# A change to a kernel

A Trainium2 kernel in Tile. Each change is traced through the code before it is run; then its result is given, and at the end why.

## The inputs

From the reference program:

~~~python
D_MODEL = 1024
BATCH = 1
SEQ = 512
DEPTH = 1
N_META = 16
D_MIX = D_MODEL
LRU_WIDTH = D_MIX // 2
LRU_HEADS = 8
LRU_HEAD_DIM = LRU_WIDTH // LRU_HEADS
RG_LRU_C = 8.0
CONV_WIDTH = 4
CONV_LEFT = 2
FOURIER_WIDTH = D_MIX - LRU_WIDTH
FOURIER_GROUPS = 8
FOURIER_GROUP_DIM = FOURIER_WIDTH // FOURIER_GROUPS
D_IN_PROJ = 2 * LRU_WIDTH + FOURIER_WIDTH
D_FF = 2816
EPS = 1e-6
kernel_name = "hybrid_rglru_fnet_macaron_encoder"
~~~

The reference program's inputs, by name, type and shape:

~~~text
x: float32 [1, 512, 1024]
meta_tokens: float32 [16, 1024]
norm_ffn1: float32 [1, 1024]
w_ffn1_in: float32 [1, 1024, 5632]
w_ffn1_out: float32 [1, 2816, 1024]
norm_mix: float32 [1, 1024]
w_in: float32 [1, 1024, 1536]
conv_w: float32 [1, 4, 512]
conv_b: float32 [1, 512]
lru_wa_fwd: float32 [1, 8, 64, 64]
lru_ba_fwd: float32 [1, 512]
lru_wx_fwd: float32 [1, 8, 64, 64]
lru_bx_fwd: float32 [1, 512]
lru_lambda_fwd: float32 [1, 512]
lru_wa_bwd: float32 [1, 8, 64, 64]
lru_ba_bwd: float32 [1, 512]
lru_wx_bwd: float32 [1, 8, 64, 64]
lru_bx_bwd: float32 [1, 512]
lru_lambda_bwd: float32 [1, 512]
fourier_w: float32 [1, 8, 64, 64]
fourier_b: float32 [1, 512]
norm_lru_out: float32 [1, 512]
norm_fourier_out: float32 [1, 512]
w_out: float32 [1, 1024, 1024]
norm_ffn2: float32 [1, 1024]
w_ffn2_in: float32 [1, 1024, 5632]
w_ffn2_out: float32 [1, 2816, 1024]
norm_final: float32 [1024]
~~~

## The kernel

This version passes the check below.

~~~python
from contextlib import ExitStack
import numpy as np
import concourse.bass as bass
import concourse.tile as tile
from concourse import mybir
from concourse._compat import with_exitstack
F32 = mybir.dt.float32
F32R = mybir.dt.float32r
AF = mybir.ActivationFunctionType
ALU = mybir.AluOpType
P = 128
D = 1024
SEQ = 512
META = 16
T = SEQ + META
HT = T // 2
ND = D // P
DFF = 2816
NF = DFF // P
CHUNKS1 = [(0, 8), (8, 16), (16, 22)]
CHUNKS2 = [(0, 6), (6, 12), (12, 18), (18, 22)]
GROUPS = [(0, 256), (256, 512)]
WOUT = [(0, 0), (0, 1), (0, 2), (1, 0), (1, 1), (0, 3), (1, 2), (1, 3)]
WARM = 10
NL = 4
GD = 64
TT = 88
EPS = 1e-6
VECS = [("g1", 8), ("gm", 8), ("g2", 8), ("gf", 8), ("gl", 4), ("g4", 4), ("fb", 4),
        ("cw", 16), ("cb", 4), ("ba0", 4), ("bx0", 4), ("ba1", 4), ("bx1", 4), ("lam", 8)]
VOFF = {}
_o = 0
for _n, _w in VECS:
    VOFF[_n] = _o
    _o += _w
NV = _o
LOOK = 3
@with_exitstack
def encoder_layer(ctx: ExitStack, tc: tile.TileContext, xT, vecs, w1i, w1o, wm, wg, wo, w2i, w2o,
                  fw, dd, dft, out):
    nc = tc.nc
    const = ctx.enter_context(tc.tile_pool(name="const", bufs=1))
    wraw = ctx.enter_context(tc.tile_pool(name="wraw", bufs=6))
    wsp = ctx.enter_context(tc.tile_pool(name="wsp", bufs=LOOK + 1))
    xs = ctx.enter_context(tc.tile_pool(name="xs", bufs=1))
    tmp = ctx.enter_context(tc.tile_pool(name="tmp", bufs=2))
    psum = ctx.enter_context(tc.tile_pool(name="psum", bufs=4, space=bass.MemoryType.PSUM))
    def slot(name="ps"):
        return psum.tile([P, 2, 512], F32, tag="ps", name=name)
    jobs = []
    def ffn_steps(chunks, swap):
        steps = [(c, out_) for c in chunks for out_ in (False, True)]
        if swap:
            steps[-3], steps[-2] = steps[-2], steps[-3]
        return steps
    STEPS1, STEPS2 = ffn_steps(CHUNKS1, False), ffn_steps(CHUNKS2, True)
    def ffn_jobs(wi, wo_, steps):
        for (f0, f1), out_ in steps:
            if out_:
                for d in range(ND):
                    jobs.append((wo_[d][:, f0:f1, :], P, f1 - f0, P, 8))
            else:
                for j in range(f0, f1):
                    for b in range(2):
                        jobs.append((wi[j, b], P, 8, P, 2 if len(jobs) < 3 else 8))
    ffn_jobs(w1i, w1o, STEPS1)
    for m in range(4):
        jobs.append((wm[m], P, 8, P, 8))
    for c in range(NL):
        jobs.append((wg[c], P, 4, P, 8))
        jobs.append((wm[8 + c], P, 8, P, 8))
    for m in range(4):
        jobs.append((wm[4 + m], P, 8, P, 8))
    for b in range(4):
        jobs.append((dft[b], TT, 3, HT, 8))
    for half, dp in WOUT:
        jobs.append((wo[half, dp], P, 8, P, 8))
    ffn_jobs(w2i, w2o, STEPS2)
    ready = {}
    state = {"load": 0, "next": 0, "use": 0}
    raws = {}
    def load(i):
        src, p, n, m, per = jobs[i]
        raw = wraw.tile([P, 1024], F32, tag="raw", name="raw")
        raws[i] = raw
        for k in range(0, n, per):
            e = min(n, k + per)
            yield nc.sync.dma_start(raw[:p, k * m: e * m].rearrange("p (n m) -> p n m", m=m), src[:, k:e, :])
    def prep(i, dest=None):
        src, p, n, m, per = jobs[i]
        if i not in raws:
            for _ in load(i):
                pass
        raw = raws.pop(i)
        if dest is None:
            hi = wsp.tile([P, 1024], F32R, tag="whi", name="whi")
            lo = wsp.tile([P, 1024], F32R, tag="wlo", name="wlo")
        else:
            hi, lo = dest(i)
        for k in range(0, n, per):
            s = slice(k * m, min(n, k + per) * m)
            nc.scalar.activation(hi[:p, s], raw[:p, s], AF.Copy)
            nc.vector.tensor_tensor(lo[:p, s], raw[:p, s], hi[:p, s].bitcast(F32), op=ALU.subtract)
            yield
        ready[i] = (hi[:p, : n * m].rearrange("p (n m) -> p n m", m=m),
                    lo[:p, : n * m].rearrange("p (n m) -> p n m", m=m))
    def block(dest=None):
        i = state["use"]
        state["use"] += 1
        while state["next"] < min(len(jobs), i + LOOK + 1):
            for _ in prep(state["next"], dest):
                pass
            state["next"] += 1
        return ready.pop(i)
    def mm3(outs, wh, wl, xh, xl, first, last):
        for i, o in enumerate(outs):
            nc.tensor.matmul(o, wh, xh[i], start=first, stop=False)
        for i, o in enumerate(outs):
            nc.tensor.matmul(o, wh, xl[i], start=False, stop=False)
        for i, o in enumerate(outs):
            nc.tensor.matmul(o, wl, xh[i], start=False, stop=last)
    def halves(t, n):
        return [t[:, :n]] if n <= 512 else [t[:, : n // 2], t[:, n // 2: n]]
    def psv(ps, n):
        return [ps[:, 0, :n]] if n <= 512 else [ps[:, 0, : n // 2], ps[:, 1, : n // 2]]
    def psall(ps, n):
        return ps[:, 0, :n] if n <= 512 else ps[:, :, : n // 2]
    def like(t, n):
        return t[:, :n] if n <= 512 else t[:, :n].rearrange("p (a b) -> p a b", a=2)
    ones = const.tile([P, P], F32, name="ones")
    nc.vector.memset(ones, 1.0)
    epsc = const.tile([P, 1], F32, name="epsc")
    nc.vector.memset(epsc, EPS)
    V = const.tile([P, NV], F32, name="V")
    nc.sync.dma_start(V, vecs)
    def vec(name, i=0):
        return V[:, VOFF[name] + i: VOFF[name] + i + 1]
    hall = xs.tile([P, ND, T], F32, tag="h", name="hall")
    h = [hall[:, d, :] for d in range(ND)]
    loads = [load(i) for i in range(3)]
    for d in range(0, ND, 2):
        nc.sync.dma_start(h[d], xT[d])
        for g in loads:
            next(g)
        nc.sync.dma_start(h[d + 1], xT[d + 1])
    warm = slot("warm")
    for _ in range(WARM):
        nc.tensor.matmul(warm[:, 0, :P], ones, ones, start=True, stop=True)
    def split_to(hi, lo, src, scale=None):
        if scale is None:
            nc.scalar.activation(hi, src, AF.Copy)
            nc.vector.tensor_tensor(lo, src, hi.bitcast(F32), op=ALU.subtract)
        else:
            nc.scalar.activation(hi, src, AF.Copy, scale=scale)
            nc.vector.scalar_tensor_tensor(lo, src, scale, hi.bitcast(F32), op0=ALU.mult, op1=ALU.subtract)
    def gained(g, t0, n, d):
        xh = xs.tile([P, T], F32R, tag=f"xh{d}", name=f"xh{d}")
        xl = xs.tile([P, T], F32R, tag=f"xl{d}", name=f"xl{d}")
        split_to(xh[:, :n], xl[:, :n], h[d][:, t0:t0 + n], vec(g, d))
        return xh, xl
    def add_square(ss, src, n, first):
        if first:
            nc.scalar.activation(ss[:, :n], src, AF.Square)
        else:
            sq = tmp.tile([P, T], F32, tag="sq", name="sq")
            nc.scalar.activation(sq[:, :n], src, AF.Square)
            nc.vector.tensor_tensor(ss[:, :n], ss[:, :n], sq[:, :n], op=ALU.add)
    def rstd_of(ss, n, width, name):
        ps = slot("psn")
        for o, x in zip(psv(ps, n), halves(ss, n)):
            nc.tensor.matmul(o, ones, x, start=True, stop=True)
        r = tmp.tile([P, T], F32, tag="rstd", name=name)
        nc.scalar.activation(like(r, n), psall(ps, n), AF.Sqrt, scale=1.0 / width, bias=epsc)
        nc.vector.reciprocal(r[:, :n], r[:, :n])
        return r
    def new_ss():
        return tmp.tile([P, T], F32, tag="ss", name="ss")
    def ffn(X, ss, t0, n, steps, on_done, tail, lead=None):
        st = {"R": ss} if lead else {}
        with tc.tile_pool(name="ffn", bufs=10) as fp, tc.tile_pool(name="ffnt", bufs=2) as ft:
            def gate_up(pg, pu):
                R = st["R"]
                g = ft.tile([P, T], F32, tag="g", name="g")
                u = ft.tile([P, T], F32, tag="u", name="u")
                nc.vector.tensor_tensor(like(g, n), psall(pg, n), like(R, n), op=ALU.mult)
                nc.scalar.activation(g[:, :n], g[:, :n], AF.Silu)
                nc.vector.tensor_tensor(like(u, n), psall(pu, n), like(R, n), op=ALU.mult)
                nc.vector.tensor_tensor(u[:, :n], u[:, :n], g[:, :n], op=ALU.mult)
                ah = fp.tile([P, T], F32R, tag="ah", name="ah")
                al = fp.tile([P, T], F32R, tag="al", name="al")
                split_to(ah[:, :n], al[:, :n], u[:, :n])
                return ah, al
            def project(ps):
                wh, wl = block()
                for k in range(ND):
                    mm3(psv(ps, n), wh[:, k], wl[:, k], halves(X[k][0], n), halves(X[k][1], n), k == 0, k == ND - 1)
            acts = {}
            for (f0, f1), out_ in steps:
                if not out_:
                    for j in range(f0, f1):
                        if lead is not None and j < 2:
                            ps = lead[:2] if j == 0 else [lead[2], slot("pu")]
                            if j == 1:
                                project(ps[1])
                            acts[j] = gate_up(ps[0], ps[1])
                            continue
                        pg, pu = slot("pg"), slot("pu")
                        project(pg)
                        if "R" not in st:
                            st["R"] = rstd_of(ss, n, D, "r")
                        project(pu)
                        acts[j] = gate_up(pg, pu)
                elif f1 == NF and tail is not None:
                    tail([acts[j] for j in range(f0, f1)], ft)
                else:
                    for d in range(ND):
                        ps = slot("po")
                        wh, wl = block()
                        for k in range(f1 - f0):
                            ah, al = acts[f0 + k]
                            mm3(psv(ps, n), wh[:, k], wl[:, k], halves(ah, n), halves(al, n), k == 0, k == f1 - f0 - 1)
                        hl = like(h[d][:, t0:t0 + n], n)
                        nc.vector.scalar_tensor_tensor(hl, psall(ps, n), 0.5, hl, op0=ALU.mult, op1=ALU.add)
                        if f1 == NF:
                            on_done(d)
    X = []
    lead = [slot(f"lead{i}") for i in range(3)]
    preps = [prep(i) for i in range(3)]
    ss = new_ss()
    for d in range(ND):
        X.append(gained("g1", 0, T, d))
        if d % 2 == 0:
            for g in preps:
                next(g)
        if d > 0:
            add_square(ss, h[d - 1], T, d == 1)
    add_square(ss, h[ND - 1], T, False)
    for g in preps:
        next(g, None)
    state["next"] = state["use"] = 3
    W3 = [ready.pop(i) for i in range(3)]
    for k in range(ND):
        if k == ND - 1:
            R = rstd_of(ss, T, D, "r1")
        for i in range(3):
            mm3(psv(lead[i], T), W3[i][0][:, k], W3[i][1][:, k], halves(X[k][0], T), halves(X[k][1], T),
                k == 0, k == ND - 1)
    ss = new_ss()
    XM = []
    def done1(d):
        XM.append(gained("gm", 0, T, d))
        add_square(ss, h[d], T, d == 0)
    ffn(X, R, 0, T, STEPS1, done1, None, lead)
    wfc = wraw.tile([P, 1024], F32, tag="raw", name="wfc")[:, :NL * P]
    nc.sync.dma_start(wfc.rearrange("p (c m) -> p c m", m=P), fw)
    ddc = wraw.tile([P, 1024], F32, tag="raw", name="ddc")[:, :2 * P]
    nc.sync.dma_start(ddc.rearrange("p (c m) -> p c m", m=P), dd)
    sp8 = const.tile([P, 8], F32, name="sp8")
    nsp8 = const.tile([P, 8], F32, name="nsp8")
    lam = V[:, VOFF["lam"]: VOFF["lam"] + 8]
    z = const.tile([P, 8], F32, name="z")
    q = const.tile([P, 8], F32, name="q")
    s2 = const.tile([P, 8], F32, name="s2")
    nc.vector.tensor_scalar(sp8, lam, -1.0, 0.0, op0=ALU.mult, op1=ALU.max)
    nc.vector.scalar_tensor_tensor(z, lam, -1.0, lam, op0=ALU.mult, op1=ALU.min)
    nc.scalar.activation(z, z, AF.Exp)
    nc.vector.tensor_scalar(q, z, 2.0, None, op0=ALU.add)
    nc.vector.reciprocal(q, q)
    nc.vector.tensor_tensor(z, z, q, op=ALU.mult)
    nc.vector.tensor_tensor(s2, z, z, op=ALU.mult)
    nc.vector.tensor_scalar(q, s2, 1.0 / 17.0, None, op0=ALU.mult)
    for k in range(15, 1, -2):
        nc.vector.scalar_tensor_tensor(q, q, 1.0 / k, s2, op0=ALU.add, op1=ALU.mult)
    nc.vector.scalar_tensor_tensor(q, q, 1.0, z, op0=ALU.add, op1=ALU.mult)
    nc.vector.scalar_tensor_tensor(sp8, q, 2.0, sp8, op0=ALU.mult, op1=ALU.add)
    nc.vector.tensor_scalar(nsp8, sp8, -8.0, None, op0=ALU.mult)
    nc.vector.tensor_scalar(sp8, sp8, 8.0, None, op0=ALU.mult)
    pqh = const.tile([P, NL, 2 * P], F32R, name="pqh")
    pql = const.tile([P, NL, 2 * P], F32R, name="pql")
    ps = slot("pspq")
    psf = ps.rearrange("p a (b m) -> p (a b) m", m=2 * P)
    for c in range(NL):
        for b in range(2):
            nc.tensor.matmul(psf[:, c, b * P:(b + 1) * P], ddc[:, b * P:(b + 1) * P], wfc[:, c * P:(c + 1) * P],
                             start=True, stop=True)
    split_to(pqh, pql, psf)
    X2 = []
    ss2 = new_ss()
    with tc.tile_pool(name="mx", bufs=1) as mx, tc.tile_pool(name="mt", bufs=2) as mt:
        def wt(name, dtype=F32):
            return mx.tile([P, T], dtype, tag="w", bufs=23, name=name)
        def project():
            ps = slot("pm")
            wh, wl = block()
            for k in range(ND):
                mm3(psv(ps, T), wh[:, k], wl[:, k], halves(XM[k][0], T), halves(XM[k][1], T), k == 0, k == ND - 1)
            return ps
        xc = []
        for c in range(NL):
            ps = project()
            if c == 0:
                R = rstd_of(ss, T, D, "rm")
            xp = mt.tile([P, T + 4], F32, tag="t", bufs=3, name="xp")
            nc.vector.memset(xp[:, 0:2], 0.0)
            nc.vector.memset(xp[:, T + 2:T + 4], 0.0)
            nc.vector.tensor_tensor(xp[:, 2:T + 2].rearrange("p (a b) -> p a b", a=2), psall(ps, T), like(R, T), op=ALU.mult)
            y = wt(f"xc{c}")
            nc.scalar.activation(y, xp[:, 0:T], AF.Identity, scale=vec("cw", 0 + c), bias=vec("cb", c))
            for k in range(1, 4):
                nc.vector.scalar_tensor_tensor(y, xp[:, k:k + T], vec("cw", 4 * k + c), y, op0=ALU.mult, op1=ALU.add)
            xc.append(y)
        hs = []
        vv = []
        for pair in range(2):
            lru = []
            for c in (2 * pair, 2 * pair + 1):
                xch = mt.tile([P, T], F32R, tag="xch", name="xch")
                xcl = mt.tile([P, T], F32R, tag="xcl", name="xcl")
                split_to(xch, xcl, xc[c])
                wh, wl = block()
                gates = []
                for b in range(4):
                    ps = slot("pgate")
                    mm3(psv(ps, T), wh[:, b], wl[:, b], halves(xch, T), halves(xcl, T), True, True)
                    gt = wt(f"gt{b}")
                    nc.scalar.activation(like(gt, T), psall(ps, T), AF.Sigmoid, bias=vec(("ba0", "bx0", "ba1", "bx1")[b], c))
                    gates.append(gt)
                lru += [(c, 0, gates[0], gates[1]), (c, 1, gates[2], gates[3])]
                ps = project()
                v = mt.tile([P, T], F32, tag="t", bufs=3, name="v")
                nc.vector.tensor_tensor(like(v, T), psall(ps, T), like(R, T), op=ALU.mult)
                sd = mt.tile([P, 2, HT], F32, tag="t", bufs=3, name="sd")
                nc.vector.tensor_tensor(sd[:, 0], v[:, :HT], v[:, HT:], op=ALU.add)
                nc.vector.tensor_tensor(sd[:, 1], v[:, :HT], v[:, HT:], op=ALU.subtract)
                sdh = mx.tile([P, 2, HT], F32R, tag=f"sdh{c}", name=f"sdh{c}")
                sdl = mx.tile([P, 2, HT], F32R, tag=f"sdl{c}", name=f"sdl{c}")
                split_to(sdh, sdl, sd)
                vv.append((sdh, sdl))
            aa = []
            for c, dr, r, i in lru:
                a = wt("a")
                nc.scalar.activation(a, r, AF.Exp, scale=nsp8[:, 4 * dr + c: 4 * dr + c + 1])
                nc.scalar.activation(r, r, AF.Tanh, scale=sp8[:, 4 * dr + c: 4 * dr + c + 1])
                sq = mt.tile([P, T], F32, tag="t", bufs=3, name="sqa")
                nc.scalar.activation(sq, a, AF.Square)
                nc.vector.scalar_tensor_tensor(r, sq, 1.0, r, op0=ALU.add, op1=ALU.mult)
                nc.vector.tensor_tensor(i, i, xc[c], op=ALU.mult)
                aa.append(a)
            for (c, dr, r, i), a in zip(lru, aa):
                nc.scalar.activation(r, r, AF.Sqrt)
                nc.vector.tensor_tensor(i, i, r, op=ALU.mult)
                if dr == 0:
                    nc.vector.tensor_tensor_scan(r, a, i, 0.0, op0=ALU.mult, op1=ALU.add)
                else:
                    nc.vector.tensor_tensor_scan(r[:, ::-1], a[:, ::-1], i[:, ::-1], 0.0, op0=ALU.mult, op1=ALU.add)
            for e in range(2):
                f, b = lru[2 * e][2], lru[2 * e + 1][2]
                nc.vector.tensor_tensor(f[:, META:T], f[:, META:T], b[:, META:T], op=ALU.add)
                hs.append(f[:, META:T])
        gate = []
        for c in range(NL):
            ps = project()
            gt = wt(f"gate{c}")
            nc.vector.tensor_tensor(like(gt, T), psall(ps, T), like(R, T), op=ALU.mult)
            gate.append(gt)
        for gt in gate:
            nc.scalar.activation(gt, gt, AF.Gelu_apprx_tanh)
        def normed(y, g, r, part):
            parts = []
            for c in range(NL):
                yh, yl = part(c, "h"), part(c, "l")
                nc.vector.scalar_tensor_tensor(y[c], y[c], vec(g, c), r[:, :SEQ], op0=ALU.mult, op1=ALU.mult)
                split_to(yh[:, :SEQ], yl[:, :SEQ], y[c])
                parts.append((yh, yl))
            return parts
        yf = [wt(f"yf{c}") for c in range(NL)]
        tabs = {}
        def features(s):
            par, t3 = divmod(s, 3)
            ps = slot("pA")
            pf = ps.rearrange("p a (b m) -> p (a b) m", m=2 * P)
            for c in range(NL):
                lh = vv[c][0][:, par, t3 * TT:(t3 + 1) * TT]
                ll = vv[c][1][:, par, t3 * TT:(t3 + 1) * TT]
                mm3([pf[:TT, c, :]], lh, ll, [pqh[:, c, :]], [pql[:, c, :]], True, True)
            at = []
            for e in range(2):
                i = 2 * (s % 3) + e
                ah = xs.tile([P, 2, 2 * P], F32R, tag=f"xh{i}", name="ah")
                al = xs.tile([P, 2, 2 * P], F32R, tag=f"xl{i}", name="al")
                split_to(ah[:TT], al[:TT], pf[:TT, 2 * e:2 * e + 2])
                at += [(ah[:TT, i], al[:TT, i]) for i in range(2)]
            return at
        def tokens(s, A, py):
            par, t3 = divmod(s, 3)
            for c in range(NL):
                for b, (xh, xl) in enumerate(tabs[par]):
                    cols = slice(b * P, (b + 1) * P)
                    mm3([py[c // 2][:, c % 2, :HT]], A[c][0][:, cols], A[c][1][:, cols], [xh[:, t3]], [xl[:, t3]],
                        t3 == 0 and b == 0, t3 == 2 and b == 1)
                if t3 == 2:
                    yv = yf[c].rearrange("f (j q) -> f j q", q=2)[:, :, par]
                    nc.scalar.activation(yv, py[c // 2][:, c % 2, :HT], AF.Identity, bias=vec("fb", c))
        ssl = new_ss()
        A = features(0)
        for s in range(6):
            A_next = features(s + 1) if s < 5 else None
            if s % 3 == 0:
                tabs[s // 3] = [block(), block()]
                py = [slot("py0"), slot("py1")]
            tokens(s, A, py)
            A = A_next
            if s == 2:
                for c in range(NL):
                    nc.vector.tensor_tensor(hs[c], hs[c], gate[c][:, META:T], op=ALU.mult)
                    add_square(ssl, hs[c], SEQ, c == 0)
            if s == 4:
                rl = rstd_of(ssl, SEQ, NL * P, "rl")
        yl4 = normed(hs, "gl", rl, lambda c, p: wt("yl4", F32R))
        ssf = new_ss()
        for c in range(NL):
            add_square(ssf, yf[c][:, META:T], SEQ, c == 0)
        acc = {}
        for step, (half, dp) in enumerate(WOUT):
            wh, wl = block()
            if step == 1:
                rf = rstd_of(ssf, SEQ, NL * P, "rf")
                yf4 = normed([y[:, META:T] for y in yf], "g4", rf,
                             lambda c, p: mx.tile([P, T], F32R, tag=f"sd{p}{c}", name="yf4"))
            if dp not in acc:
                acc[dp] = slot("pw")
            for e in range(2):
                d = 2 * dp + e
                for k, (yh, yl) in enumerate(yf4 if half else yl4):
                    mm3([acc[dp][:, e, :]], wh[:, e * 4 + k], wl[:, e * 4 + k], [yh[:, :SEQ]], [yl[:, :SEQ]],
                        half == 0 and k == 0, half == 1 and k == NL - 1)
                if half:
                    nc.vector.tensor_tensor(h[d][:, META:T], acc[dp][:, e, :], h[d][:, META:T], op=ALU.add)
                    X2.append(gained("g2", META, SEQ, d))
                    add_square(ss2, h[d][:, META:T], SEQ, d == 0)
    def tail(acts, ft):
        def late(i):
            d = i - (len(jobs) - ND)
            return (xs.tile([P, T], F32R, tag=f"xh{d}", name="tailh"), xs.tile([P, T], F32R, tag=f"xl{d}", name="taill"))
        blocks = [block(late) for _ in range(ND)]
        nt = len(acts)
        def out_group(t0, t1):
            n = t1 - t0
            total = tmp.tile([P, 2, 256], F32, tag="ss", name="total")
            for dp in range(ND // 2):
                ps = slot("pt")
                for e in range(2):
                    wh, wl = blocks[2 * dp + e]
                    for k, (ah, al) in enumerate(acts):
                        mm3([ps[:, e, :n]], wh[:, k], wl[:, k], [ah[:, t0:t1]], [al[:, t0:t1]], k == 0, k == nt - 1)
                hv = hall[:, 2 * dp:2 * dp + 2, META + t0:META + t1]
                nc.vector.scalar_tensor_tensor(hv, ps[:, :, :n], 0.5, hv, op0=ALU.mult, op1=ALU.add)
                if dp == 0:
                    nc.scalar.activation(total[:, :, :n], hv, AF.Square)
                else:
                    sq = tmp.tile([P, 2, 256], F32, tag="sq", name="sq")
                    nc.scalar.activation(sq[:, :, :n], hv, AF.Square)
                    nc.vector.tensor_tensor(total[:, :, :n], total[:, :, :n], sq[:, :, :n], op=ALU.add)
                yield total
        def finish(t0, t1, total):
            n = t1 - t0
            ps = slot("pss")
            for e in range(2):
                nc.tensor.matmul(ps[:, 0, :n], ones, total[:, e, :n], start=e == 0, stop=e == 1)
            r = tmp.tile([P, T], F32, tag="rstd", name="r3")
            nc.scalar.activation(r[:, :n], ps[:, 0, :n], AF.Sqrt, scale=1.0 / D, bias=epsc)
            nc.vector.reciprocal(r[:, :n], r[:, :n])
            for d0 in range(0, ND, 2):
                o = ft.tile([P, 2, 256], F32, tag="o", bufs=4, name="o")
                for d in range(d0, d0 + 2):
                    nc.vector.scalar_tensor_tensor(o[:, d - d0, :n], h[d][:, META + t0:META + t1], vec("gf", d), r[:, :n],
                                                   op0=ALU.mult, op1=ALU.mult)
                nc.sync.dma_start(out[d0:d0 + 2, :, t0:t1].rearrange("d p t -> p d t"), o[:, :, :n])
        pending = None
        for t0, t1 in GROUPS:
            for i, total in enumerate(out_group(t0, t1)):
                if i == 0 and pending:
                    finish(*pending)
            pending = (t0, t1, total)
        finish(*pending)
    ffn(X2, ss2, META, SEQ, STEPS2, None, tail)
def _constants():
    i = np.arange(GD)
    ang = 2.0 * np.pi * (np.outer(i, i) % GD) / GD
    dd = np.zeros((P, 2, P), np.float32)
    for g in range(2):
        s = slice(g * GD, (g + 1) * GD)
        dd[s, 0, s] = np.cos(ang)
        dd[s, 1, s] = np.sin(ang)
    sc = 1.0 / np.sqrt(T * GD)
    t = np.arange(HT)
    dft = np.zeros((4, TT, 3, HT), np.float32)
    for par in range(2):
        ang = 2.0 * np.pi * (np.outer(t, 2 * t + par) % T) / T
        for b, m in enumerate((np.cos(ang) * sc, -np.sin(ang) * sc)):
            dft[2 * par + b] = m.reshape(3, TT, HT).transpose(1, 0, 2)
    return dd, dft
def _cols(v):
    return v.reshape(-1, P).T
def _layout(i):
    c = np.ascontiguousarray
    a = {}
    a["xT"] = c(np.concatenate([i["meta_tokens"], i["x"][0]], axis=0).T.reshape(ND, P, T))
    v = {
        "g1": i["norm_ffn1"][0], "gm": i["norm_mix"][0], "g2": i["norm_ffn2"][0], "gf": i["norm_final"],
        "gl": i["norm_lru_out"][0], "g4": i["norm_fourier_out"][0], "fb": i["fourier_b"][0],
        "cw": i["conv_w"][0].reshape(-1), "cb": i["conv_b"][0],
        "ba0": i["lru_ba_fwd"][0], "bx0": i["lru_bx_fwd"][0], "ba1": i["lru_ba_bwd"][0], "bx1": i["lru_bx_bwd"][0],
        "lam": np.concatenate([i["lru_lambda_fwd"][0], i["lru_lambda_bwd"][0]]),
    }
    a["vecs"] = c(np.concatenate([_cols(v[n]) for n, _ in VECS], axis=1))
    for n, k in (("w1i", "w_ffn1_in"), ("w2i", "w_ffn2_in")):
        a[n] = c(i[k][0].reshape(ND, P, 2, NF, P).transpose(3, 2, 1, 0, 4))
    for n, k in (("w1o", "w_ffn1_out"), ("w2o", "w_ffn2_out")):
        a[n] = c(i[k][0].reshape(NF, P, ND, P).transpose(2, 1, 0, 3))
    a["wm"] = c(i["w_in"][0].reshape(ND, P, 12, P).transpose(2, 1, 0, 3))
    wg = np.zeros((NL, P, 4, P), np.float32)
    for b, k in enumerate(("lru_wa_fwd", "lru_wx_fwd", "lru_wa_bwd", "lru_wx_bwd")):
        for hd in range(8):
            s = slice((hd % 2) * GD, (hd % 2 + 1) * GD)
            wg[hd // 2, s, b, s] = i[k][0, hd]
    a["wg"] = wg
    a["wo"] = c(i["w_out"][0].reshape(2, 4, P, 4, 2, P).transpose(0, 3, 2, 4, 1, 5).reshape(2, 4, P, 8, P))
    fw = np.zeros((P, NL, P), np.float32)
    for g in range(8):
        s = slice((g % 2) * GD, (g % 2 + 1) * GD)
        fw[s, g // 2, s] = i["fourier_w"][0, g]
    a["fw"] = fw
    a["dd"], a["dft"] = _constants()
    return a
_ORDER = ["xT", "vecs", "w1i", "w1o", "wm", "wg", "wo", "w2i", "w2o", "fw", "dd", "dft"]
def kernel(**inputs):
    import concourse.bacc as bacc
    from concourse.bass_utils import run_bass_kernel_spmd as run
    nc = bacc.Bacc("TRN2", target_bir_lowering=False, num_devices=1)
    data = _layout({k: np.asarray(v) for k, v in inputs.items()})
    arrays, args = {}, []
    for name in _ORDER:
        a = data[name]
        arrays[f"in_{name}"] = a
        args.append(nc.dram_tensor(f"in_{name}", a.shape, mybir.dt.from_np(a.dtype), kind="ExternalInput").ap())
    args.append(nc.dram_tensor("out_0", (ND, P, SEQ), F32, kind="ExternalOutput").ap())
    with tile.TileContext(nc) as tc:
        encoder_layer(tc, *args)
    r = run(nc, [arrays], core_ids=[0])
    got = r.results[0]["out_0"]
    return np.ascontiguousarray(got.reshape(D, SEQ).T)[None]
~~~

## The check

Each version is built for the chip and then run in the instruction-level simulator with its race detector on. The run must end, and the outputs must be finite and agree with the reference within bounds. A version can fail by a data race, a semaphore race, a deadlock, NaN or inf, wrong values, a read of memory that it has not written, or a refusal by the build. The simulator fills memory that was never written with NaN and refuses most reads of bytes that still belong to an earlier tile. Tile gives a tile its slot at its first write; tiles of one tag take their slots in the order in which the code first writes them, while other ready work may be reordered; a deadlock over slots is found when the kernel is built.

## Change 1, to the kernel above

~~~diff
--- before.py
+++ after.py
@@ -40,7 +40,7 @@
                   fw, dd, dft, out):
     nc = tc.nc
     const = ctx.enter_context(tc.tile_pool(name="const", bufs=1))
-    wraw = ctx.enter_context(tc.tile_pool(name="wraw", bufs=6))
+    wraw = ctx.enter_context(tc.tile_pool(name="wraw", bufs=5))
     wsp = ctx.enter_context(tc.tile_pool(name="wsp", bufs=LOOK + 1))
     xs = ctx.enter_context(tc.tile_pool(name="xs", bufs=1))
     tmp = ctx.enter_context(tc.tile_pool(name="tmp", bufs=2))
@@ -288,7 +288,7 @@
     ss2 = new_ss()
     with tc.tile_pool(name="mx", bufs=1) as mx, tc.tile_pool(name="mt", bufs=2) as mt:
         def wt(name, dtype=F32):
-            return mx.tile([P, T], dtype, tag="w", bufs=23, name=name)
+            return mx.tile([P, T], dtype, tag="w", bufs=25, name=name)
         def project():
             ps = slot("pm")
             wh, wl = block()
@@ -309,52 +309,55 @@
             for k in range(1, 4):
                 nc.vector.scalar_tensor_tensor(y, xp[:, k:k + T], vec("cw", 4 * k + c), y, op0=ALU.mult, op1=ALU.add)
             xc.append(y)
-        hs = []
         vv = []
-        for pair in range(2):
-            lru = []
-            for c in (2 * pair, 2 * pair + 1):
-                xch = mt.tile([P, T], F32R, tag="xch", name="xch")
-                xcl = mt.tile([P, T], F32R, tag="xcl", name="xcl")
-                split_to(xch, xcl, xc[c])
-                wh, wl = block()
-                gates = []
-                for b in range(4):
-                    ps = slot("pgate")
-                    mm3(psv(ps, T), wh[:, b], wl[:, b], halves(xch, T), halves(xcl, T), True, True)
-                    gt = wt(f"gt{b}")
-                    nc.scalar.activation(like(gt, T), psall(ps, T), AF.Sigmoid, bias=vec(("ba0", "bx0", "ba1", "bx1")[b], c))
-                    gates.append(gt)
-                lru += [(c, 0, gates[0], gates[1]), (c, 1, gates[2], gates[3])]
-                ps = project()
-                v = mt.tile([P, T], F32, tag="t", bufs=3, name="v")
-                nc.vector.tensor_tensor(like(v, T), psall(ps, T), like(R, T), op=ALU.mult)
-                sd = mt.tile([P, 2, HT], F32, tag="t", bufs=3, name="sd")
-                nc.vector.tensor_tensor(sd[:, 0], v[:, :HT], v[:, HT:], op=ALU.add)
-                nc.vector.tensor_tensor(sd[:, 1], v[:, :HT], v[:, HT:], op=ALU.subtract)
-                sdh = mx.tile([P, 2, HT], F32R, tag=f"sdh{c}", name=f"sdh{c}")
-                sdl = mx.tile([P, 2, HT], F32R, tag=f"sdl{c}", name=f"sdl{c}")
-                split_to(sdh, sdl, sd)
-                vv.append((sdh, sdl))
+        lru = []
+        for c in range(NL):
+            xch = mt.tile([P, T], F32R, tag="xch", name="xch")
+            xcl = mt.tile([P, T], F32R, tag="xcl", name="xcl")
+            split_to(xch, xcl, xc[c])
+            wh, wl = block()
+            gates = []
+            for b in range(4):
+                ps = slot("pgate")
+                mm3(psv(ps, T), wh[:, b], wl[:, b], halves(xch, T), halves(xcl, T), True, True)
+                gt = wt(f"gt{b}")
+                nc.scalar.activation(like(gt, T), psall(ps, T), AF.Sigmoid, bias=vec(("ba0", "bx0", "ba1", "bx1")[b], c))
+                if b % 2 == 1:
+                    nc.vector.tensor_tensor(gt, gt, xc[c], op=ALU.mult)
+                gates.append(gt)
+            lru += [(c, 0, gates[0], gates[1]), (c, 1, gates[2], gates[3])]
+            ps = project()
+            v = mt.tile([P, T], F32, tag="t", bufs=3, name="v")
+            nc.vector.tensor_tensor(like(v, T), psall(ps, T), like(R, T), op=ALU.mult)
+            sd = mt.tile([P, 2, HT], F32, tag="t", bufs=3, name="sd")
+            nc.vector.tensor_tensor(sd[:, 0], v[:, :HT], v[:, HT:], op=ALU.add)
+            nc.vector.tensor_tensor(sd[:, 1], v[:, :HT], v[:, HT:], op=ALU.subtract)
+            sdh = mx.tile([P, 2, HT], F32R, tag=f"sdh{c}", name=f"sdh{c}")
+            sdl = mx.tile([P, 2, HT], F32R, tag=f"sdl{c}", name=f"sdl{c}")
+            split_to(sdh, sdl, sd)
+            vv.append((sdh, sdl))
+        def decays(part):
             aa = []
-            for c, dr, r, i in lru:
+            for c, dr, r, i in part:
                 a = wt("a")
                 nc.scalar.activation(a, r, AF.Exp, scale=nsp8[:, 4 * dr + c: 4 * dr + c + 1])
                 nc.scalar.activation(r, r, AF.Tanh, scale=sp8[:, 4 * dr + c: 4 * dr + c + 1])
                 sq = mt.tile([P, T], F32, tag="t", bufs=3, name="sqa")
                 nc.scalar.activation(sq, a, AF.Square)
                 nc.vector.scalar_tensor_tensor(r, sq, 1.0, r, op0=ALU.add, op1=ALU.mult)
-                nc.vector.tensor_tensor(i, i, xc[c], op=ALU.mult)
                 aa.append(a)
-            for (c, dr, r, i), a in zip(lru, aa):
+            return aa
+        hs = []
+        def scans(part, aa):
+            for (c, dr, r, i), a in zip(part, aa):
                 nc.scalar.activation(r, r, AF.Sqrt)
                 nc.vector.tensor_tensor(i, i, r, op=ALU.mult)
                 if dr == 0:
                     nc.vector.tensor_tensor_scan(r, a, i, 0.0, op0=ALU.mult, op1=ALU.add)
                 else:
                     nc.vector.tensor_tensor_scan(r[:, ::-1], a[:, ::-1], i[:, ::-1], 0.0, op0=ALU.mult, op1=ALU.add)
-            for e in range(2):
-                f, b = lru[2 * e][2], lru[2 * e + 1][2]
+            for e in range(len(part) // 2):
+                f, b = part[2 * e][2], part[2 * e + 1][2]
                 nc.vector.tensor_tensor(f[:, META:T], f[:, META:T], b[:, META:T], op=ALU.add)
                 hs.append(f[:, META:T])
         gate = []
@@ -363,6 +366,11 @@
             gt = wt(f"gate{c}")
             nc.vector.tensor_tensor(like(gt, T), psall(ps, T), like(R, T), op=ALU.mult)
             gate.append(gt)
+            part = lru[:4] if c < 2 else lru[4:]
+            if c % 2 == 0:
+                aa = decays(part)
+            else:
+                scans(part, aa)
         for gt in gate:
             nc.scalar.activation(gt, gt, AF.Gelu_apprx_tanh)
         def normed(y, g, r, part):
@@ -410,11 +418,11 @@
                 py = [slot("py0"), slot("py1")]
             tokens(s, A, py)
             A = A_next
-            if s == 2:
+            if s == 0:
                 for c in range(NL):
                     nc.vector.tensor_tensor(hs[c], hs[c], gate[c][:, META:T], op=ALU.mult)
                     add_square(ssl, hs[c], SEQ, c == 0)
-            if s == 4:
+            if s == 2:
                 rl = rstd_of(ssl, SEQ, NL * P, "rl")
         yl4 = normed(hs, "gl", rl, lambda c, p: wt("yl4", F32R))
         ssf = new_ss()
@@ -545,7 +553,7 @@
         arrays[f"in_{name}"] = a
         args.append(nc.dram_tensor(f"in_{name}", a.shape, mybir.dt.from_np(a.dtype), kind="ExternalInput").ap())
     args.append(nc.dram_tensor("out_0", (ND, P, SEQ), F32, kind="ExternalOutput").ap())
-    with tile.TileContext(nc) as tc:
+    with tile.TileContext(nc, linearize=True) as tc:
         encoder_layer(tc, *args)
     r = run(nc, [arrays], core_ids=[0])
     got = r.results[0]["out_0"]
~~~

### Trace

1. The hunks, in order.
 - `wraw` goes from 6 to 5 buffers (tag `raw`, 4096 B each).
 - `wt` goes from 23 to 25 buffers (tag `w`, 2112 B each).
 - The pair loop becomes one loop over c = 0..3. `i * xc[c]` moves to just after its sigmoid. The decay and scan code become `decays(part)` and `scans(part, aa)`.
 - The gate loop calls `decays` at c = 0, 2 and `scans` at c = 1, 3.
 - The `hs * gate` products move from s == 2 to s == 0, and `rl` moves from s == 4 to s == 2.
 - `TileContext(nc)` becomes `TileContext(nc, linearize=True)`.

2. Space during the mixer, in bytes per partition.
 - const: 512 + 32 + 352 + 160 + 8192 = 9248.
 - wraw: 20480. wsp: 4·2·4096 = 32768.
 - xs: 16896 + 16·2112 = 50688. tmp: 6·2112 = 12672.
 - mx: 25·2112 + 8·2112 = 69696.
 - mt: 4·2112 + 3·2144 = 14880.
 - The sum is 210432. The Trainium skill's SBUF page gives about 208 KiB usable, or 212992. The growth is 2·2112 − 4096 = 128, so it fits with about 2,400 to spare.

3. Do five `raw` slots suffice? `prep` loads a raw and reads it to the end within its own call. Only the opening three loads live together. `wfc` and `ddc` hold two until the `psf` matmuls, before the next `block()`. At most three are held at once, so this closes.

4. Tag `w`, run by hand.
 - Four `xc` and 16 `gt` make 20. Each `xc[c]` is last read by the moved multiply at b = 3 of its own c.
 - gate0 makes 21 and the four `a` of the first part make 25. With the `xc` released, 21 are live.
 - gate1 takes a freed slot, giving 22. `scans(lru[:4])` then releases four `a`, four `i` and two backward `r`.
 - gate2 and four more `a` reach 17 live. gate3 makes 18.
 - Later, 4 `hs`, 4 `yf` and 8 `yl4` make 16.
 - Slots come from a free pool, so the long-lived `hs` do not block a ring. No shortage arises.

5. Does the recurrence keep its values? `gates[1]` and `gates[3]` are the input gates, matching `b % 2 == 1`. They are multiplied by `xc[c]` once; the old multiply is gone. `r` still goes through exp, tanh, `(sq + 1) * r` and sqrt before `i * r` and the scan. `part` is `lru[:4]` for c = 0, 1 and `lru[4:]` for c = 2, 3, and `aa` comes from the preceding trip. `range(len(part) // 2)` is 2, so `hs` ends as channels 0..3. Values are unchanged, and the operands are SBUF float32 on VectorE and ScalarE as before.

6. Is any moved read early? At s == 0 `hs` holds four entries and every `gate[c]` has been through the gelu. `ssl` is complete before `rl` at s == 2, and `rl` is read only after the loop. This closes.

7. PSUM has four two-bank slots. At s == 0 `features(1)` takes a `pA` and then py0 and py1 are written; the first `pA` was released by its splits. At s == 2 two `py` are held, plus `pA` for `features(3)`, and `psn` makes four. `rstd` has two slots: `R` ends with the gate projections, so `rl` finds one. WOUT holds acc0, acc1, acc2 at most, with `rf`'s `psn` taken while only acc0 and acc1 are live. This closes.

8. The last hunk: which places depend on work being reordered past an instruction that waits for a slot? By its name `linearize=True` keeps instructions in the order of the code; the definition is not printed. Every place that asks for a slot before its holder's last read must then be found.

9. The ordinary weight stream first. `block()` for job i preps through i + 3, with wsp at `LOOK + 1` = 4. Prep i + 3 takes the slot of i − 1, whose matmuls already stand earlier in the code. The opening three jobs are also read before `block()` for job 3. In order, this works.

10. Now `tabs[s // 3] = [block(), block()]`. Call the first table job i (`dft[0]`). The last gate projection used i − 1 and prepped through i + 2.
 - The first `block()` preps i + 3, taking the slot of i − 1. `whi` slots hold i, i + 1, i + 2, i + 3: all four.
 - The second `block()` returns i + 1, but first its `while` runs to `min(len(jobs), i + 1 + 4)`, so it preps i + 4 (`wo[0, 0]`). Its `nc.scalar.activation(hi..., AF.Copy)` is the first write of a fifth `whi`.
 - Job i is last read in `tokens` at s == 2, through `xh[:, t3]`, and job i + 1 likewise. Jobs i + 2 and i + 3 are read from s == 3. All of these reads stand after that write in the code.
 So the write waits for a release whose readers come later.

11. How does the printed kernel live with this? Without the flag, other ready work may be reordered: the copy of i + 4 is held back while `tokens(0)` to `tokens(2)` are issued, after which slot i is free. The only order fixed within tag `whi` is that of first writes, which this respects. The same occurs at s == 3, where `tabs[1]` preps i + 6 while i + 2 is held.

12. With program order enforced, `tokens(0)` may not pass the copy of i + 4. That copy needs one of four slots whose holders' last reads are behind it, which is a cycle. Neither `LOOK`, `wsp` nor the `tabs` line was altered to remove it.

13. The tail: the block before it leaves three last-chunk tables in wsp, and the other five go through `late` into `xh{d}`/`xl{d}`, whose X2 readers stand earlier. No second cycle appears.

14. The reordered arithmetic, the slot counts and the space all close. What remains is the linearized order meeting `[block(), block()]`, which asks for five `whi` tiles from four slots. It does not depend on timing, and the build finds it before any value is computed. The one doubt is the flag's exact meaning. The forecast is a slot deadlock at build.

Verdict before the run: it deadlocks (chance of passing: 30 in 100).

### Result

The version deadlocked.

~~~text
DeadlockException: Deadlock detected!
Tile whi_5277 (needed by I-5279, InstActivation from kernel.py::102) is waiting for a slot of tag 'whi' (without tag= or offset=, a tile's tag is its name) of pool 'wsp' (bufs=4); all of that tag's slots are held by whi_4998, whi_5069, whi_5150, whi_5271.
If the tiles on a line above must be live at the same time, raise bufs= for their tag or give some of them another tag.
  line 556, in kernel: with tile.TileContext(nc, linearize=True) as tc:
~~~

## Trying a fix

Step 10 found this. `whi_5277`, written by `I-5279`, fits job i + 4; `whi_4998`, `whi_5069`, `whi_5150` and `whi_5271` fit the four tables in `bufs=4`. The repair tried here stops each pair's second `block()` from prepping a fifth; raising `bufs` by one costs 8192 bytes, with about 2,400 spare.

~~~diff
--- before.py
+++ after.py
@@ -105,8 +105,8 @@
         ready[i] = (hi[:p, : n * m].rearrange("p (n m) -> p n m", m=m),
                     lo[:p, : n * m].rearrange("p (n m) -> p n m", m=m))
-    def block(dest=None):
+    def block(dest=None, look=LOOK):
         i = state["use"]
         state["use"] += 1
-        while state["next"] < min(len(jobs), i + LOOK + 1):
+        while state["next"] < min(len(jobs), i + look + 1):
             for _ in prep(state["next"], dest):
                 pass
@@ -415,5 +415,5 @@
             A_next = features(s + 1) if s < 5 else None
             if s % 3 == 0:
-                tabs[s // 3] = [block(), block()]
+                tabs[s // 3] = [block(), block(look=LOOK - 1)]
                 py = [slot("py0"), slot("py1")]
             tokens(s, A, py)
~~~

At s == 0 the pair now stops at i + 3. At s == 3 it preps i + 4 and i + 5 into the slots of i and i + 1, read by then. The first `WOUT` block preps i + 6 and i + 7 after the last tables are read. Space and arithmetic stay as they were. The other tags close in code order by the same count, so the remaining risk is an unseen effect of `linearize=True`. Chance of passing: 88 in 100.

The patched version passed the check.

The run confirms that the patch cures the fault: under `linearize=True` the build ends and the outputs agree. The patched version was not run on a chip. The rest of change 1 is kept. What it gives up is one job of lookahead at each pair in `tabs`: jobs i + 4 and i + 6 are prepared later in the code. The parts of change 1 were not tested one by one.

## Why change 1 failed

The rule comes from the check's text and the message: a tile gets its slot at its first write, and that write must wait while every slot of its tag is held. With the order of the code kept, a write that finds every slot of its tag taken therefore needs at least one holder whose last use stands earlier in the code than that write; the other holders may still be read later.

Before the change, `tile.TileContext(nc)` let ready `tokens` work be ordered ahead of the waiting copy.

On a chip. The build stops while the instructions are being ordered, so no program exists and nothing reaches a chip.

The trace in hindsight. Steps 8 to 12 decided it.

One side remark is false. Step 7 says "`rf`'s `psn` taken while only acc0 and acc1 are live". `rf` is computed at step == 1, before `if dp not in acc`, so only acc0 is live. The count stays within four slots.

Step 8 took the meaning of `linearize=True` from its name; the deadlock, and the pass once the early request was gone, agree with that reading. Steps 3 to 7 concern other resources and the values, which the first build, stopped part-way through the ordering, did not test to the end; the patched version passed with them.

To carry over. When a change makes Tile keep the code's order, find each place that prefetches past the slot count, such as two `block()` calls before either result is read, and check that at each first write of a tile at least one slot of its tag is free, or has a holder whose last use stands earlier in the code.
